# A change to a kernel

A Trainium2 kernel in Tile. Each change is traced through the code before it is run; then its result is given, and at the end why.

## The inputs

From the reference program:

~~~python
D_MODEL = 1024
BATCH = 1
SEQ = 1024
DEPTH = 2
EPS = 1e-6
GRID_W = 64
D_MIX = D_MODEL
HEAD_DIM = 64
ATT_HEADS = (D_MIX // 2) // HEAD_DIM
ATT_KV_HEADS = 2
ATT_GROUP = ATT_HEADS // ATT_KV_HEADS
ATT_WIDTH = ATT_HEADS * HEAD_DIM
KV_WIDTH = ATT_KV_HEADS * HEAD_DIM
ATT_SCALE = HEAD_DIM ** -0.5
Q_BLOCK = 128
ROPE_THETA = 10000.0
ROPE_AXIS_DIM = HEAD_DIM // 2
HGRN_WIDTH = D_MIX // 4
HGRN_DK = 64
HGRN_DV = 64
HGRN_HEADS = HGRN_WIDTH // HGRN_DV
HGRN_CHUNK = 16
CONV_WIDTH = D_MIX - ATT_WIDTH - HGRN_WIDTH
CONV_KERNEL = 31
CONV_PAD = (CONV_KERNEL - 1) // 2
D_FF = 4 * D_MODEL
IN_COLS = ATT_WIDTH + 2 * KV_WIDTH + 5 * HGRN_WIDTH + 2 * CONV_WIDTH
kernel_name = "hybrid_parallel_heads_encoder"
_drawn_inputs = setup_inputs
def setup_inputs(seed: int = 0) -> dict:
    key = jax.random.key(seed)
    ks = jax.random.split(key, 16)
    n = lambda k, shape: jax.random.normal(k, shape, jnp.float32)
    return {
        "x": n(ks[0], (BATCH, SEQ, D_MODEL)),
        "w_in": n(ks[1], (DEPTH, D_MODEL, IN_COLS)) * D_MODEL ** -0.5,
        "w_out": n(ks[2], (DEPTH, D_MIX, D_MODEL)) * D_MIX ** -0.5,
        "norm_mix": 1.0 + 0.05 * n(ks[3], (DEPTH, D_MODEL)),
        "norm_mlp": 1.0 + 0.05 * n(ks[4], (DEPTH, D_MODEL)),
        "q_norm": 1.0 + 0.05 * n(ks[5], (DEPTH, HEAD_DIM)),
        "k_norm": 1.0 + 0.05 * n(ks[6], (DEPTH, HEAD_DIM)),
        "hgrn_lb_fwd": 0.5 * n(ks[7], (DEPTH, HGRN_WIDTH)),
        "hgrn_lb_bwd": 0.5 * n(ks[8], (DEPTH, HGRN_WIDTH)),
        "hgrn_norm": 1.0 + 0.05 * n(ks[9], (DEPTH, HGRN_WIDTH)),
        "conv_w": n(ks[10], (DEPTH, CONV_KERNEL, CONV_WIDTH)) * CONV_KERNEL ** -0.5,
        "conv_b": 0.02 * n(ks[11], (DEPTH, CONV_WIDTH)),
        "conv_ln_g": 1.0 + 0.05 * n(ks[12], (DEPTH, CONV_WIDTH)),
        "conv_ln_b": 0.02 * n(ks[13], (DEPTH, CONV_WIDTH)),
        "w_mlp_in": n(ks[14], (DEPTH, D_MODEL, D_FF)) * D_MODEL ** -0.5,
        "w_mlp_out": n(ks[15], (DEPTH, D_FF, D_MODEL)) * D_FF ** -0.5,
    }
def setup_inputs(seed=0):
    import zlib
    import numpy as np
    out = dict(_drawn_inputs(seed))
    spreads = {}
    factors = {'q_norm': 8.0, 'k_norm': 8.0, 'hgrn_norm': 2.9, 'conv_b': 3.613, 'conv_ln_b': 7.071}
    for name, (base, spread) in spreads.items():
        noise = np.random.default_rng([zlib.crc32(name.encode()), seed]).standard_normal(out[name].shape)
        drawn = base * np.exp(spread * noise) if base else spread * noise
        out[name] = __import__('jax').numpy.asarray(drawn.astype(out[name].dtype))
    for name, factor in factors.items():
        out[name] = (out[name] * factor).astype(out[name].dtype)
    return out
~~~

## The kernel

This version passes the check below. Parts that the changes do not touch are left out, as marked.

~~~python
from contextlib import ExitStack
import numpy as np
import concourse.bass as bass
import concourse.tile as tile
from concourse import mybir
from concourse._compat import with_exitstack
F32 = mybir.dt.float32
F32R = mybir.dt.float32r
I32 = mybir.dt.int32
U8 = mybir.dt.uint8
AF = mybir.ActivationFunctionType
ALU = mybir.AluOpType
AX = mybir.AxisListType
P = 128
L = 1024
DM = 1024
KT = DM // P
DFF = 4096
DEPTH = 2
ZT = 20
EPS = 1e-6
CK = 31
CPAD = 15
LEVELS = (2, 4, 8, 16, 32, 64)
NPAIR = DFF // P // 2
SG = 4
NAMES = ("M1", "M2", "M5", "M3", "M6", "M7", "M4")
ZORDER = (16, 18, 17, 19, 6, 10, 12, 14, 8, 5, 4, 0, 1, 2, 3, 7, 11, 13, 15, 9)
PAR = {}
_n = 0
for _name, _w in (
    ("nmix", 8), ("nmlp", 8), ("qn", 1), ("kn", 1), ("lbf", 2), ("lbb", 2), ("hn", 2),
    ("cw", 2 * CK), ("cb", 2), ("lg", 2), ("lb", 2),
):
    PAR[_name] = (_n, _w)
    _n += _w
NPAR = _n
@with_exitstack
def tile_hybrid_trunk(
    ctx: ExitStack,
    tc: tile.TileContext,
    xin: bass.AP,
    w_in: bass.AP,
    w_out: bass.AP,
    w1: bass.AP,
    w2: bass.AP,
# ... lines 47 to 51 left out
):
    nc = tc.nc
    cnt = [0]
    def nm(s):
        cnt[0] += 1
        return f"{s}_{cnt[0]}"
    class Pool:
        def __init__(self, name, side="left", space=None):
            self.st = ExitStack()
            kw = {} if space is None else {"space": space}
            if space is None:
                kw["side"] = side
            self.p = self.st.enter_context(tc.tile_pool(name=nm(name), bufs=1, **kw))
        def t(self, shape, tag, bufs=1, dt=F32):
            return self.p.tile(list(shape), dt, tag=tag, name=nm(tag), bufs=bufs)
        def close(self):
            self.st.close()
    dram = Pool("dram", space=bass.MemoryType.DRAM)
    psum = Pool("psum", space=bass.MemoryType.PSUM)
    cst = Pool("cst")
    wp = Pool("wp")
    sp_ = Pool("sp")
    for p in (dram, psum, cst, wp, sp_):
        ctx.callback(p.close)
    mixd = dram.t([4, P, L], "mixd")
    xd = dram.t([KT, P, L], "xd")
    qd = dram.t([4, P, L], "qd")
    kd = dram.t([P, L], "kd")
    gd = dram.t([2, P, L], "gd")
    xmd = dram.t([KT, P, L], "xmd")
    ad = dram.t([DFF // P // 2, 7, P, 512], "ad")
    def ps2():
        return psum.t([P, 2, 512], "S2", bufs=2)
    def psc():
        return psum.t([P, 512], "c", bufs=2)
    def pse():
        return psum.t([P, 512], "e", bufs=2)
    def tmp(shape=(P, L), dt=F32):
        return sp_.t(shape, "tmp", bufs=4, dt=dt)
    def x8(shape=(P, L), dt=F32):
        return sp_.t(shape, "x8", bufs=8, dt=dt)
    par = cst.t([P, DEPTH, NPAR], "par")
    cons = cst.t([P, 260], "cons")
# ... lines 95 to 99 left out
    same_head = cons[:, 132:260]
    def pv(l, name, i=0, w=1):
        o, n = PAR[name]
        return par[:, l, o + i : o + i + w]
    lbt = cst.t([P, DEPTH, 2, 2], "lbt")
    oml = cst.t([P, DEPTH, 2, 2], "oml")
    e_ = cst.t([P, DEPTH, 2, 2], "lbe")
    m_ = cst.t([P, 2, 2], "lbm")
    def lower_bounds():
# ... lines 109 to 112 left out
        for l in range(DEPTH):
            nc.vector.tensor_tensor(e_[:, l], lbv[l], m_, op=ALU.subtract)
        nc.scalar.activation(e_, e_, AF.Exp)
        nc.vector.tensor_tensor(m_, e_[:, 0], e_[:, 1], op=ALU.add)
        nc.vector.reciprocal(m_, m_)
        for l in range(DEPTH):
            nc.vector.tensor_tensor(e_[:, l], e_[:, l], m_, op=ALU.mult)
        nc.vector.tensor_tensor(lbt[:, 0], e_[:, 0], e_[:, 0], op=ALU.subtract)
        nc.vector.tensor_tensor(m_, e_[:, 0], e_[:, 1], op=ALU.add)
        nc.vector.tensor_tensor(lbt[:, 1], m_, e_[:, 0], op=ALU.subtract)
        nc.vector.tensor_scalar(oml, lbt, -1.0, 1.0, op0=ALU.mult, op1=ALU.add)
    def rstd(src, n, scale):
        a = cst.t([P, 16], "nwa", bufs=2)[:, :n]
        y = cst.t([P, 16], "nwy", bufs=3)[:, :n]
        t = cst.t([P, 16], "nwt", bufs=2)[:, :n]
        nc.vector.tensor_scalar(a, src, scale, EPS, op0=ALU.mult, op1=ALU.add)
        nc.vector.tensor_scalar(y.bitcast(I32), a.bitcast(I32), -0.5, 1597463007.0, op0=ALU.mult, op1=ALU.add)
        for _ in range(3):
            nc.vector.scalar_tensor_tensor(t, y, -0.5, y, op0=ALU.mult, op1=ALU.mult)
            nc.vector.tensor_tensor(t, t, a, op=ALU.mult)
            nc.vector.scalar_tensor_tensor(y, t, 1.5, y, op0=ALU.add, op1=ALU.mult)
        return y
    def tok_sums(dst, src, rhs):
        n = rhs.shape[1]
        for tt in range(8):
            nc.tensor.matmul(
                dst[:, tt * n : (tt + 1) * n], src[:, tt * P : (tt + 1) * P], rhs, start=True, stop=True
            )
    def widen(compact, heads):
        w = tmp((P, 8, heads, P // heads))
        nc.scalar.activation(
            w,
            compact.rearrange("p (a b) -> p a b", b=heads).unsqueeze(3).to_broadcast([P, 8, heads, P // heads]),
            AF.Copy,
        )
        return w.rearrange("p a b c -> p a (b c)")
    def flip(w, half):
        b = pse()
        for q in range(4):
            nc.tensor.transpose(b[:, q * P : (q + 1) * P], w[:, half * 4 + q], ident)
        return b
    wsrc, wready = [], []
    for l in range(DEPTH):
        wsrc += [(w_in[l, c], nc.vector) for c in ZORDER]
        wsrc += [(w_out[l, j], nc.gpsimd) for j in range(KT)]
    def wnext(ahead=2):
        wahead(ahead + 1)
        return wready.pop(0)
    def wahead(n):
        while wsrc and len(wready) < n:
            wready.append(wtile(*wsrc.pop(0)))
    def wtile(src, eng):
        raw = wp.t([P, 1024], "raw", bufs=2)
        nc.sync.dma_start(raw, src)
        hi = wp.t([P, 1024], "whi", bufs=3, dt=F32R)
        lo = wp.t([P, 1024], "wlo", bufs=3, dt=F32R)
        nc.scalar.activation(hi, raw, AF.Copy)
        eng.tensor_tensor(lo, raw, hi.bitcast(F32), op=ALU.subtract)
        return hi, lo
    def split(x, hi, lo, g=None, eng=nc.vector):
        if g is None:
            nc.scalar.activation(hi, x, AF.Copy)
            eng.tensor_tensor(lo, x, hi.bitcast(F32), op=ALU.subtract)
        else:
            nc.scalar.activation(hi, x, AF.Copy, scale=g)
            nc.vector.scalar_tensor_tensor(lo, x, g, hi.bitcast(F32), op0=ALU.mult, op1=ALU.subtract)
    def dense(*a):
        drain(dense_steps(*a))
    def dense_steps(zp, whi, wlo, xs, order=range(KT)):
        order = list(order)
        for k in order:
# ... lines 184 to 187 left out
            for w, xx, first, last in ((wh, xh, f, False), (wh, xl, False, False), (wl, xh, False, z)):
                for h in range(2):
                    nc.tensor.matmul(
                        zp[h] if type(zp) is list else zp[:, h, :], w, xx[:, h * 512 : (h + 1) * 512], start=first, stop=last
                    )
            yield
    def norm_stats(ssq):
        sp = pse()
        tok_sums(sp, ssq, ones)
        rc = cst.t([P, 8], "Rc", bufs=2)
        nc.vector.tensor_copy(rc, rstd(sp[:, 0:8], 8, 1.0 / DM))
        w = widen(rc, 1)
        rb = sp_.t([P, L], "Rb")
        for h in range(2):
            nc.scalar.activation(rb[:, h * 512 : (h + 1) * 512], flip(w, h), AF.Copy)
        return rc, rb
    class Norm:
        def __init__(self, gain, ssq=None):
            self.xs, self.gain, self.order, self.sums = [None] * KT, gain, [], 0
            self.ssq = tmp() if ssq is None else ssq
        def add(self, k, x, sq=True):
            xh = xsp.t([P, L], "xs", bufs=16, dt=F32R)
            xl = xsp.t([P, L], "xs", bufs=16, dt=F32R)
            split(x, xh, xl, self.gain(k))
            self.xs[k] = (xh, xl)
            self.order.append(k)
            if sq:
                self.square(x)
        def square(self, x, eng=nc.gpsimd):
            if self.sums == 0:
                nc.scalar.activation(self.ssq, x, AF.Square)
            else:
                sq = tmp()
                nc.scalar.activation(sq, x, AF.Square)
                eng.tensor_tensor(self.ssq, self.ssq, sq, op=ALU.add)
            self.sums += 1
        def done(self):
            self.rc, self.rb = norm_stats(self.ssq)
            return self.rc, self.rb
        def sum_rows(self):
            all_ones = tmp((P, P))
            nc.gpsimd.memset(all_ones, 1.0)
            for half in halves(self.ssq):
                s = pse()
                nc.tensor.matmul(s, all_ones, half, start=True, stop=True)
                nc.scalar.activation(half, s, AF.Copy)
            return self.ssq
    def halves(t):
        return t[:, 0:512], t[:, 512:1024]
    def drain(gen):
        for _ in gen:
            pass
    xsp = Pool("xs")
    norm = Norm(lambda k: pv(0, "nmix", k))
    xk = [x8() for _ in range(KT)]
    for k in range(KT):
        if k < 2:
            wready.append(wtile(*wsrc.pop(0)))
            nc.sync.dma_start(*((par, par_d) if k == 0 else (cons, const_d)))
        nc.sync.dma_start(xk[k], xin[k])
        norm.add(k, xk[k], sq=False)
    for k in range(KT):
        norm.square(xk[k], nc.vector)
    lower_bounds()
    for l in range(DEPTH):
        src_d = xin if l == 0 else xd
        xs = norm.xs
        hg = Pool("hg", side="right")
        zcols = list(ZORDER)
        def norm_now(got=[]):
            if not got:
                got.append(norm.done())
            return got[0]
        def zsteps(col, then):
            assert zcols.pop(0) == col
            whi, wlo = wnext()
            if col == ZORDER[2]:
                zp = [psc(), psc()]
            else:
                zp = ps2()
            yield from dense_steps(zp, whi, wlo, xs, norm.order)
            then(zp if type(zp) is list else zp.rearrange("p a b -> p (a b)"))
            yield
        def ztile(col):
            got = []
            drain(zsteps(col, got.append))
            return got[0]
        def evac(zp, dst):
            rb = norm_now()[1]
            if type(zp) is list:
                for o, z, b in zip(halves(dst), zp, halves(rb)):
                    nc.vector.tensor_tensor(o, z, b, op=ALU.mult)
            else:
                nc.vector.tensor_tensor(dst, zp, rb, op=ALU.mult)
        us = []
        def conv_in(i):
            a, s, got = tmp(), tmp(), []
            yield from zsteps(16 + i, got.append)
            for k, _ in enumerate(zsteps(18 + i, got.append)):
                if k == (4 if l == 0 else 0):
# ... lines 288 to 313 left out
        def conv_all():
            yield from conv(0)
            yield from conv(1)
            yield from conv_tail(ys)
# ... lines 318 to 353 left out
        class Hgrn:
            def __init__(self, ls, mid=lambda: None):
                self.ls = ls
                X = self.X = hg.t([P, 4, L], "X")
                T = self.T = hg.t([P, 2, L], "T")
# ... lines 359 to 424 left out
            def scores(self, lev):
                X = self.X
# ... lines 427 to 457 left out
            def core(self):
# ... lines 459 to 491 left out
                for d in range(2):
                    U = pse()
# ... lines 494 to 541 left out
                gate = tmp()
                nc.sync.dma_start(gate, gd[ls])
                nc.gpsimd.tensor_tensor(o, o, gate, op=ALU.mult)
                w = widen(r, 2)
                for h in range(2):
                    sl = o[:, h * 512 : (h + 1) * 512]
                    nc.vector.tensor_tensor(sl, sl, flip(w, h), op=ALU.mult)
                nc.sync.dma_start(mixd[ls], o)
                yield
        drain(conv_in(0))
# ... lines 552 to 554 left out
        if l == 0:
            mraw = x8((P, len(LEVELS), P))
            nc.sync.dma_start(mraw, mask_d)
            nc.vector.tensor_copy(masks, mraw)
        h0 = Hgrn(0)
        ropeC = x8()
        ropeS = x8()
        nc.sync.dma_start(ropeC, rope_d[0])
        nc.sync.dma_start(ropeS, rope_d[1])
        swap = [(i + 16) % 32 for i in range(32)]
        def rope(x):
            sh = tmp()
            nc.vector.stream_shuffle(sh, x, swap)
            nc.gpsimd.tensor_tensor(x, x, ropeC, op=ALU.mult)
            nc.vector.tensor_tensor(sh, sh, ropeS, op=ALU.mult)
            nc.vector.tensor_tensor(x, x, sh, op=ALU.add)
        VS = []
        def vpart(zp):
            v = tmp()
            evac(zp, v)
            yield
            VS[:] = [x8((P, 8, P), dt=F32R) for _ in range(2)]
            for hf in range(2):
                vp = pse()
# ... lines 579 to 582 left out
                for g in range(2):
                    hi = VS[g][:, hf * 4 : hf * 4 + 4, 0:64]
                    nc.scalar.activation(hi, vp[:, :, 64 * g : 64 * g + 64], AF.Copy)
                    nc.vector.tensor_tensor(
                        VS[g][:, hf * 4 : hf * 4 + 4, 64:128], vp[:, :, 64 * g : 64 * g + 64], hi.bitcast(F32),
                        op=ALU.subtract,
                    )
        def kpart(zp):
            kz = tmp()
            evac(zp, kz)
            sq = tmp()
            nc.scalar.activation(sq, kz, AF.Square)
# ... lines 595 to 597 left out
            krw = widen(rstd(sp[:, 0:16], 16, 1.0 / 64), 2)
            nc.gpsimd.tensor_scalar(kz, kz, pv(l, "kn"), 0.0, op0=ALU.mult, op1=ALU.add)
            rope(kz)
            for h in range(2):
                sl = kz[:, h * 512 : (h + 1) * 512]
                nc.vector.tensor_tensor(sl, sl, flip(krw, h), op=ALU.mult)
            nc.sync.dma_start(kd, kz)
        r2 = cst.t([P, 8], "r2")
        nc.vector.tensor_tensor(r2, rc, rc, op=ALU.mult)
        nqc = cst.t([P, 4, 16], "nqc")
        def qpart(zp, j):
            qz = tmp()
            sq = tmp()
            nc.scalar.activation(sq, zp, AF.Square)
            nc.scalar.activation(qz, zp, AF.Copy, scale=pv(l, "qn"))
            yield
            sp = pse()
# ... lines 615 to 624 left out
            rope(qz)
            nc.sync.dma_start(qd[j], qz)
        def qkv():
            rest = []
            def start(part):
                rest.append(part)
                next(part)
            for col, part in [(5, vpart), (4, kpart)] + [(j, lambda zp, j=j: qpart(zp, j)) for j in range(4)]:
                for k, _ in enumerate(zsteps(col, lambda zp: start(part(zp)))):
                    if k == 2 and rest:
                        drain(rest.pop(0))
                    yield
            drain(rest.pop(0))
        qg = qkv()
        for _ in h0.core():
            for g in (qg, cg, qg, cg):
                next(g, None)
        drain(qg)
        while not ys[1:]:
            next(cg)
        KH, KL = [], []
        def keys(g):
            kk = tmp()
            nc.sync.dma_start(kk[0:64], kd[64 * g : 64 * g + 64])
            nc.sync.dma_start(kk[64:128], kd[64 * g : 64 * g + 64])
            kh = x8(dt=F32R)
            kl = x8(dt=F32R)
            split(kk, kh, kl)
            KH.append(kh)
            KL.append(kl)
        units = [(h, half, qt) for h in range(8) for half in range(2) for qt in range(4)]
        QSs, Ps, PTs, mrs = {}, {}, {}, {}
        def att_query(hf):
            h, half, _ = units[hf * 4]
            j, hh = h // 2, h % 2
            qq, QS = halves(x8()) if hf == 0 else (tmp((P, 512)), None)
            for r in range(2):
                nc.sync.dma_start(
                    qq[64 * r : 64 * r + 64], qd[j, 64 * hh : 64 * hh + 64, half * 512 : half * 512 + 512]
                )
            QS = ap_.t([P, 512], "QS", bufs=2, dt=F32R) if QS is None else QS.bitcast(F32R)
            nc.scalar.activation(QS, qq, AF.Copy)
            eng = nc.gpsimd if hf > 1 else nc.vector
            eng.tensor_tensor(QS[64:128], qq[64:128], QS[64:128].bitcast(F32), op=ALU.subtract)
            QSs[hf] = QS
        def att_scores(u):
            h, half, qt = units[u]
            j, hh, g = h // 2, h % 2, h // 4
            S = ps2()
# ... lines 674 to 681 left out
            if u == 0:
                Pt = x8((P, 2, 512))
            elif u == 1:
                Pt = hg.t([P, 2, 512], "m4", bufs=5)
# ... lines 686 to 689 left out
            )
            nc.scalar.activation(Pt, Pt, AF.Exp, bias=mx[:, 1:2], scale=-1.0, accum_out=mx[:, 2:3])
            nc.vector.reciprocal(mx[:, 3:4], mx[:, 2:3])
            nc.gpsimd.tensor_scalar(Pt, Pt, mx[:, 3:4], 0.0, op0=ALU.mult, op1=ALU.add)
            Ps[u] = Pt
        att_query(0)
# ... lines 696 to 698 left out
        drain(cg)
        xsp.close()
        ap_ = Pool("att")
        keys(1)
        def att_flip(u, hb):
# ... lines 704 to 713 left out
            src = t.rearrange("p (a b) -> p a b", a=4)
            nc.scalar.activation(hi, src, AF.Copy)
            nc.vector.tensor_tensor(lo, src, hi.bitcast(F32), op=ALU.subtract)
        PVs = {}
        def att_values(pr, hb):
            h, half, _ = units[pr * 2]
            j, hh, g = h // 2, h % 2, h // 4
            if j not in mrs:
                mrs[j] = x8()
            if pr % 2 == 0 and hb == 0:
                PVs[0] = pse()
# ... lines 725 to 734 left out
            if pr % 2 == 1 and hb == 1:
                rows = slice(64 * hh, 64 * hh + 64)
                ot = tmp((P, 2, 512))
                nc.scalar.activation(ot[rows, 0], pvp[64:128], AF.Copy)
                nc.scalar.activation(ot[rows, 1], pvp[0:64], AF.Copy)
                nc.gpsimd.tensor_tensor(
                    mrs[j][rows, half * 512 : half * 512 + 512], ot[rows, 0], ot[rows, 1], op=ALU.add
                )
        mixs = [None] * KT
        def mix_split(k, raw, pool, tag, bufs, eng=nc.vector):
            mh = pool.t([P, L], tag, bufs=bufs, dt=F32R)
            ml = pool.t([P, L], tag, bufs=bufs, dt=F32R)
            split(raw, mh, ml, eng=eng)
            mixs[k] = (mh, ml)
        NU = len(units)
        mxp = None
        todo = [6, 7, 4, 5]
        for u in range(NU):
            if u % 4 == 0 and u + 4 < NU:
                att_query(u // 4 + 1)
            if u + 2 < NU:
                att_scores(u + 2)
            att_flip(u, 0)
            if u >= 2:
                att_values(u // 2 - 1, u % 2)
            att_flip(u, 1)
            if gen is not None and u % 2 == 0:
                try:
                    next(gen)
                except StopIteration:
                    gen = None
                    hg.close()
                    mxp = Pool("mx", side="right")
            if mxp is not None:
                if todo:
                    k = todo.pop(0)
                    mr = tmp()
                    nc.sync.dma_start(mr, mixd[(k - 4) % 4])
                    mix_split(k, mr, mxp, "mx", 14)
                for j in (0, 1):
                    if u >= 16 * j + 18 and mixs[j] is None:
                        mix_split(j, mrs[j], mxp, "mx", 14)
        att_values(NU // 2 - 1, 0)
        att_values(NU // 2 - 1, 1)
        ap_.close()
        xsp = Pool("xs")
        mix_split(2, mrs[2], mxp, "mx", 14)
        mix_split(3, mrs[3], xsp, "xs", 16)
        xT = []
        norm = Norm(lambda k: None, sp_.t([P, L], "Rb"))
        for j in range(KT):
            xt = tmp()
            nc.sync.dma_start(xt, src_d[j])
            whi, wlo = wnext(min(2, KT - 1 - j))
            zp = ps2()
            dense(zp, whi, wlo, mixs, (6, 7, 4, 5, 0, 1, 2, 3))
            nc.vector.tensor_tensor(xt, xt, zp.rearrange("p a b -> p (a b)"), op=ALU.add)
            nc.sync.dma_start(xmd[j], xt)
            if j < KT - 1:
                norm.square(xt)
            xT.append(x8())
            nc.scalar.activation(xT[j], xt, AF.Copy, scale=pv(l, "nmlp", j))
        mxp.close()
        mtp = Pool("mt", side="right")
        xs = norm.xs
        last_l = l == DEPTH - 1
        def m_t():
            return mtp.t([P, L], "m", bufs=14)
        def b_t():
            return xsp.t([P, L], "xs", bufs=16)
        def ordered(e, i):
            if chain is not None:
                if e in chain:
                    tc.add_manual_dep(i.ins, chain[e].name, mybir.DependencyInfo(
                        mybir.DependencyClass.NoSync, mybir.DependencyReason.DATA), reason="order")
                chain[e] = i.ins
        def parts(src, box):
            hi, lo = halves(box.bitcast(F32R))
            if type(src) is tuple:
                s = tmp((P, 512))
                ordered("p", nc.gpsimd.tensor_tensor(s, *src, op=ALU.add))
                src = s
            ordered("a", nc.scalar.activation(hi, src, AF.Copy))
            ordered("v", nc.vector.tensor_tensor(lo, src, hi.bitcast(F32), op=ALU.subtract))
            return hi, lo
        chain = {}
        def add(dst, a, b):
            nc.gpsimd.tensor_tensor(dst, a, b, op=ALU.add)
        def sub(dst, a, b):
            ordered("p", nc.gpsimd.tensor_tensor(dst, a, b, op=ALU.subtract))
        PASSES = ((0, 0), (0, 1), (1, 0))
        def store_half(p, name, t):
            nc.sync.dma_start(ad[p, NAMES.index(name)], t)
        PASSES = ((0, 0), (0, 1), (1, 0))
        def store_halves(p, names, t):
            for n, h in zip(names, halves(t)):
                nc.sync.dma_start(ad[p, NAMES.index(n)], h)
        def side(p, o, c, d):
            (b11, b12), (b21, b22) = halves(o[0]), halves(o[1])
            (t1, t2), (t3, t4) = halves(c), halves(d)
            nc.sync.dma_start(ad[p, NAMES.index("M1")], b11)
            store_halves(p, ("M2", "M3"), o[1])
            nc.gpsimd.tensor_tensor(t1, b12, b11, op=ALU.subtract)
            nc.gpsimd.tensor_tensor(t2, b22, t1, op=ALU.subtract)
            store_halves(p, ("M5", "M6"), c)
            nc.gpsimd.tensor_tensor(t4, b21, t2, op=ALU.subtract)
            nc.gpsimd.tensor_tensor(t3, b22, b12, op=ALU.subtract)
            store_halves(p, ("M7", "M4"), d)
        R4 = range(4)
        def unit(kh, n, kt):
            return xT[4 * kh + kt][:, n * 512 : (n + 1) * 512]
        BC, B = {}, {}
        def x_parts(name):
            if name == "M1":
                B[1] = [unit(0, 0, kt) for kt in R4]
                BC[name] = [parts(B[1][kt], b_t()) for kt in R4]
                B[2] = [unit(0, 1, kt) for kt in R4]
            elif name == "M2":
                B[3] = [unit(1, 0, kt) for kt in R4]
                BC[name] = [parts(B[3][kt], b_t()) for kt in R4]
                B[4] = [unit(1, 1, kt) for kt in R4]
            elif name == "M5":
                BC[name] = []
                for kt in R4:
                    nc.vector.tensor_tensor(B[1][kt], B[2][kt], B[1][kt], op=ALU.subtract)
                    BC[name].append(parts(B[1][kt], b_t()))
            elif name == "M3":
                BC[name] = [parts(B[4][kt], m_t()) for kt in R4]
            elif name == "M6":
                for kt in R4:
                    sub(B[2][kt], B[4][kt], B[2][kt])
                    nc.vector.tensor_tensor(B[4][kt], B[4][kt], B[1][kt], op=ALU.subtract)
                BC[name] = [parts(B[4][kt], m_t()) for kt in R4]
            elif name == "M4":
                for kt in R4:
                    sub(B[3][kt], B[3][kt], B[4][kt])
                BC[name] = [parts(B[3][kt], m_t()) for kt in R4]
            else:
                BC[name] = [parts(B[2][kt], m_t() if kt < 2 else b_t()) for kt in R4]
        def w_split(name, a11, a12, a21, a22, box):
            if name == "M3":
                sub(a12, a12, a11)
            src = {"M1": a11, "M2": a12, "M5": (a21, a22), "M6": a11, "M3": a12, "M4": a22, "M7": a21}[name]
            both = parts(src, box)
            if name == "M5":
                sub(a21, a11, a21)
                sub(a11, a22, a21)
            return both
        wflip = [0]
        def w_box():
            wflip[0] += 1
            return wp.t([P, 1024], "whi" if wflip[0] % 2 else "wlo", bufs=3)
        raws, WC = {}, {}
        def load_pair(p):
            raws[p] = []
            for i in range(2):
                t = wp.t([P, 1024], "raw", bufs=2) if p % 2 == 0 else b_t()
                nc.sync.dma_start(t, w1[l, 2 * p + i])
                raws[p].append(t)
        def spare(p, first=False):
            return tmp() if p % 2 == 0 or p == 1 and first else x8()
        def w_parts(p, name):
            (a11, a12), (a21, a22) = halves(raws[p][0]), halves(raws[p][1])
            WC[p, name] = w_split(name, a11, a12, a21, a22, w_box())
        st = {}
        def scaled(eng, dst, src, h):
            eng.tensor_tensor(dst, src, r2[:, h * 512 : (h + 1) * 512], op=ALU.mult)
        def product(p, name):
            d = st.setdefault(p, {})
            if name in ("M1", "M5"):
                d["P" if name == "M1" else "R"] = psc() if name == "M1" else pse()
            elif name == "M2":
                d["Q"], d["S"] = (lambda t: (t[:, 0, :], t[:, 1, :]))(ps2())
            bank = d[{"M1": "P", "M6": "P", "M7": "P", "M2": "Q", "M4": "S", "M5": "R", "M3": "R"}[name]]
            w = WC.pop((p, name))
            n = 0
            for kt in R4:
                for i, j in PASSES:
                    nc.tensor.matmul(
                        bank, w[i][:, kt * P : (kt + 1) * P], BC[name][kt][j],
                        start=n == 0 and name not in ("M6", "M7", "M3"), stop=n == 11,
                        skip_group_check=True,
                    )
                    n += 1
            def join(m, h, a, b):
                o = d["o"][m][:, h * 512 : (h + 1) * 512]
                nc.vector.tensor_tensor(o, a, b, op=ALU.add)
                nc.scalar.activation(o, o, AF.Relu)
                nc.scalar.activation(o, o, AF.Square)
                if p >= NPAIR - SG:
                    scaled(nc.vector, o, o, h)
                return o
            if name == "M1":
                d["m1"], d["r5"] = halves(spare(p, True))
                nc.scalar.activation(d["m1"], bank, AF.Copy)
            elif name == "M2":
                d["o"] = [spare(p), spare(p)]
                store_half(p, "M1", join(0, 0, bank, d["m1"]))
            elif name == "M5":
                nc.scalar.activation(d["r5"], bank, AF.Copy)
            elif name == "M3":
                nc.scalar.activation(d["m1"], bank, AF.Copy)
            elif name == "M6":
                b11, b12 = halves(d["o"][0])
                join(0, 1, bank, d["m1"])
                d["t"] = halves(x8()) + halves(x8())
                nc.vector.tensor_tensor(d["t"][0], b12, b11, op=ALU.subtract)
                store_half(p, "M5", d["t"][0])
            elif name == "M7":
                t1, t2, t3, t4 = d["t"]
                nc.scalar.activation(d["m1"], bank, AF.Copy)
                b12, b22 = d["o"][0][:, 512:1024], join(1, 1, bank, d["r5"])
                b21 = join(1, 0, d["S"], d["m1"])
                store_half(p, "M3", b22)
                store_half(p, "M2", b21)
                nc.vector.tensor_tensor(t2, b22, t1, op=ALU.subtract)
                nc.gpsimd.tensor_tensor(t3, b22, b12, op=ALU.subtract)
                nc.gpsimd.tensor_tensor(t4, b21, t2, op=ALU.subtract)
                for n, t in (("M6", t2), ("M7", t3), ("M4", t4)):
                    store_half(p, n, t)
        ORDER = ("M1", "M5", "M2", "M3", "M6", "M4", "M7")
        seq = [(p, n) for n in ORDER for p in range(2)] + [(p, n) for p in range(2, NPAIR) for n in ORDER]
        WT, AS, CB = {}, {}, {}
        def load2(sg, i):
            for q in range(SG):
                t = m_t() if i == 1 else x8() if sg > 0 else b_t() if q > 1 else wp.t([P, 1024], "raw", bufs=2)
                nc.sync.dma_start(t, w2[l, 2 * (sg * SG + q) + i])
                WT[q, i] = t
        def load_a(sg, name):
            for h in range(2):
                t = b_t() if sg == 0 and name == "M1" else m_t()
                q = sg * SG + 2 * h
                nc.sync.dma_start(
                    t.rearrange("p (q t) -> p q t", q=2),
                    ad[q : q + 2, NAMES.index(name)].rearrange("q p t -> p q t"),
                )
                yield from halves(t)
        NG = NPAIR // SG
        def parts2(sg, name, q):
            if q == 0 and sg > 0 and name in ("M1", "M2"):
                load2(sg, 0 if name == "M1" else 1)
            if q == 0:
                for n in (name, NAMES[(NAMES.index(name) + 1) % 7]):
                    g = sg + (n == "M1" and name == "M4")
                    if (g, n) not in AS and g < NG:
                        AS[g, n] = list(load_a(g, n))
            a11, a21 = halves(WT[q, 0])
            if name != "M1":
                a12, a22 = halves(WT[q, 1])
            else:
                a12, a22 = None, None
            if q < 2 or q == 2 and (name not in ("M2", "M7") or sg == NG - 1):
                boxes = b_t(), b_t()
            elif q == 2:
                boxes = tmp(), tmp()
            else:
                boxes = wp.t([P, 1024], "whi", bufs=3), wp.t([P, 1024], "wlo", bufs=3)
            CB[sg, name, q] = (
                w_split(name, a11, a12, a21, a22, boxes[0]), parts(AS[sg, name][q], boxes[1])
            )
        AHEAD = 4
        nload, nsplit = 0, 0
        for k, (p, name) in enumerate(seq):
            while nload < NPAIR and nload <= max(1, p + 1):
                load_pair(nload)
                nload += 1
            while nsplit < len(seq) and nsplit <= k + AHEAD:
                if seq[nsplit][1] not in BC:
                    x_parts(seq[nsplit][1])
                w_parts(*seq[nsplit])
                nsplit += 1
            product(p, name)
            if k == 14 - AHEAD:
                chain = None
            if k == 1:
                norm.square(xt)
            if k == 18:
                r2 = norm.sum_rows()
            if 40 <= k < 48:
                sl = r2[:, (k - 40) * P : (k - 39) * P]
                nc.vector.tensor_scalar(sl, sl, 1.0 / DM, EPS, op0=ALU.mult, op1=ALU.add)
                nc.vector.reciprocal(sl, sl)
            if k == len(seq) - 10:
                load2(0, 0)
                AS[0, "M1"] = list(load_a(0, "M1"))
            if k == len(seq) - 4:
                chain = {}
                for q in R4:
                    parts2(0, "M1", q)
            if k == len(seq) - 3:
                load2(0, 1)
        if not last_l:
            norm = Norm(lambda k: pv(l + 1, "nmix", k))
        acc = {}
        def quad(m, h, dt):
            return acc[m, dt][:, h * 512 : (h + 1) * 512]
        def residual(m, h):
            for i in range(2):
                t = m_t()
                k = 4 * m + 2 * i
                nc.sync.dma_start(
                    t.rearrange("p (q t) -> p q t", q=2),
                    xmd[k : k + 2, :, h * 512 : (h + 1) * 512].rearrange("q p t -> p q t"),
                )
                yield from halves(t)
        stages = [(sg, n) for sg in range(DFF // P // 2 // SG) for n in NAMES]
        bank = {}
        TARGET = {
            "M1": ((0, 0),), "M2": ((0, 0),), "M6": ((0, 1),), "M4": ((1, 0),), "M7": ((1, 0), (1, 1)),
            "M5": ((1, 1),), "M3": ((0, 1),),
        }
        LAST = {"M2": (0, 0), "M6": (0, 1), "M7": (1, 1), "M4": (1, 0)}
        FETCH = {"M1": (0, 0), "M3": (0, 1), "M6": (1, 1), "M7": (1, 0)}
        nparts, seen, res = 4, set(), {}
        for k, (sg, name) in enumerate(stages):
            final = sg == stages[-1][0]
            if sg == NG - 2 and name in FETCH:
                res[FETCH[name]] = list(residual(*FETCH[name]))
            if name == "M1":
                two = [ps2(), ps2()]
                bank["P"] = [two[dt % 2][:, dt // 2, :] for dt in R4]
            elif name in ("M2", "M4", "M5"):
                bank["Q"] = [psc() if dt % 2 else pse() for dt in R4]
            banks = bank["P" if name in ("M1", "M6", "M7") else "Q"]
            if final and name == "M4":
                wahead(2)
            for dt in R4:
# ... lines 1062 to 1065 left out
                for q in range(SG):
                    w, a = CB[sg, name, q]
                    for i, j in PASSES:
                        nc.tensor.matmul(
                            banks[dt], w[i][:, dt * P : (dt + 1) * P], a[j],
                            start=n == 0 and name not in ("M6", "M7", "M3"), stop=n == 3 * SG - 1,
                            skip_group_check=True,
                        )
                        n += 1
                for m, h in TARGET[name]:
                    if (m, dt) not in acc:
                        acc[m, dt] = x8() if m == 0 else m_t()
                    sl, src = quad(m, h, dt), banks[dt]
                    if (m, h, dt) not in seen:
                        seen.add((m, h, dt))
                        nc.scalar.activation(sl, src, AF.Copy)
                        continue
                    with tc.high_priority():
                        nc.vector.tensor_tensor(sl, sl, src, op=ALU.add)
                    if sg == NG - 2 and LAST.get(name) == (m, h):
                        scaled(nc.gpsimd, sl, sl, h)
                        add(sl, sl, res[m, h][dt])
                if final and last_l and name == "M7":
                    nc.sync.dma_start(out[4 + dt, :, 512:1024], quad(1, 1, dt))
                if final and name in ("M6", "M4"):
                    j = dt + (4 if name == "M4" else 0)
                    if last_l:
                        cols = slice(0, 1024 if name == "M6" else 512)
                        nc.sync.dma_start(out[j, :, cols], acc[j // 4, dt][:, cols])
                    else:
                        norm.add(j, acc[j // 4, dt])
                        nc.sync.dma_start(xd[j], acc[j // 4, dt])
        mtp.close()
    xsp.close()
def host_layout(inputs):
    f = lambda n: np.asarray(inputs[n])
    c = np.ascontiguousarray
    x = c(f("x").reshape(L, DM).T).reshape(KT, P, L)
    w_in = c(f("w_in").reshape(DEPTH, KT, P, ZT, P).transpose(0, 3, 2, 1, 4)).reshape(DEPTH, ZT, P, DM)
    w_out = c(f("w_out").reshape(DEPTH, KT, P, KT, P).transpose(0, 3, 2, 1, 4)).reshape(DEPTH, KT, P, DM)
    w1 = c(f("w_mlp_in").reshape(DEPTH, KT, P, DFF // P, P).transpose(0, 3, 2, 1, 4)).reshape(DEPTH, DFF // P, P, DM)
    w2 = c(f("w_mlp_out").reshape(DEPTH, DFF // P, P, DM))
    par = np.zeros((P, DEPTH, NPAR), np.float32)
    def put(name, a):
        o, w = PAR[name]
        par[:, :, o : o + w] = a.reshape(P, DEPTH, w)
    tiles = lambda n, k: f(n).reshape(DEPTH, k, P).transpose(2, 0, 1)
    put("nmix", tiles("norm_mix", 8))
    put("nmlp", tiles("norm_mlp", 8))
    for n, s in (("qn", "q_norm"), ("kn", "k_norm")):
        put(n, np.concatenate([f(s), f(s)], axis=1).T)
# ... lines 1117 to 1134 left out
    for ax, pos in ((0, t // 64), (1, t % 64)):
        ang = (inv[:, None] * pos[None, :].astype(np.float32)).astype(np.float32)
        cs, sn = np.cos(ang.astype(np.float64)), np.sin(ang.astype(np.float64))
        for hd in range(2):
# ... lines 1139 to 1143 left out
    for n, s in enumerate(LEVELS):
        same = (i[:, None] // (2 * s)) == (i[None, :] // (2 * s))
        diff = (i[:, None] // s) != (i[None, :] // s)
        masks[:, n] = same & diff
    return {
        "x_t": x, "w_in_t": w_in, "w_out_t": w_out, "w1_t": w1, "w2_t": w2,
        "par_t": par, "cons_t": cons, "rope_t": rope, "masks_t": masks,
    }
def kernel(**inputs):
    import concourse.bacc as _bacc
    from concourse.bass_utils import run_bass_kernel_spmd as _run
    nc = _bacc.Bacc("TRN2", target_bir_lowering=False, num_devices=1)
    arrays = host_layout(inputs)
    args = [
        nc.dram_tensor(n, a.shape, mybir.dt.from_np(a.dtype), kind="ExternalInput").ap()
        for n, a in arrays.items()
    ]
    o = nc.dram_tensor("out_t", (KT, P, L), F32, kind="ExternalOutput").ap()
# ... lines 1162 to 1164 left out
    got = np.asarray(r.results[0]["out_t"]).reshape(DM, L)
    return np.ascontiguousarray(got.T).reshape(1, L, DM)
~~~

## The check

Each version is built for the chip and then run in the instruction-level simulator with its race detector on. The run must end, and the outputs must be finite and agree with the reference within bounds. A version can fail by a data race, a semaphore race, a deadlock, NaN or inf, wrong values, a read of memory that it has not written, or a refusal by the build. The simulator fills memory that was never written with NaN and refuses most reads of bytes that still belong to an earlier tile. Tile gives a tile its slot at its first write; tiles of one tag take their slots in the order in which the code first writes them, while other ready work may be reordered; a deadlock over slots is found when the kernel is built.

## Change 1, to the kernel above

~~~diff
--- before.py
+++ after.py
@@ -1,4 +1,4 @@
-from contextlib import ExitStack
+from contextlib import ExitStack, nullcontext
 import numpy as np
 import concourse.bass as bass
 import concourse.tile as tile
@@ -783,19 +783,18 @@
         xT = []
         norm = Norm(lambda k: None, sp_.t([P, L], "Rb"))
         for j in range(KT):
-            xt = tmp()
+            xt = x8() if j < KT - 1 else tmp()
             nc.sync.dma_start(xt, src_d[j])
             whi, wlo = wnext(min(2, KT - 1 - j))
             zp = ps2()
             dense(zp, whi, wlo, mixs, (6, 7, 4, 5, 0, 1, 2, 3))
-            nc.vector.tensor_tensor(xt, xt, zp.rearrange("p a b -> p (a b)"), op=ALU.add)
-            nc.sync.dma_start(xmd[j], xt)
             if j < KT - 1:
+                nc.vector.tensor_tensor(xt, xt, zp.rearrange("p a b -> p (a b)"), op=ALU.add)
+                nc.sync.dma_start(xmd[j], xt)
                 norm.square(xt)
-            xT.append(x8())
-            nc.scalar.activation(xT[j], xt, AF.Copy, scale=pv(l, "nmlp", j))
-        mxp.close()
-        mtp = Pool("mt", side="right")
+                nc.scalar.activation(xt, xt, AF.Copy, scale=pv(l, "nmlp", j))
+                xT.append(xt)
+        xT.append(x8())
         xs = norm.xs
         last_l = l == DEPTH - 1
         def m_t():
@@ -822,24 +821,9 @@
             nc.gpsimd.tensor_tensor(dst, a, b, op=ALU.add)
         def sub(dst, a, b):
             ordered("p", nc.gpsimd.tensor_tensor(dst, a, b, op=ALU.subtract))
-        PASSES = ((0, 0), (0, 1), (1, 0))
         def store_half(p, name, t):
             nc.sync.dma_start(ad[p, NAMES.index(name)], t)
         PASSES = ((0, 0), (0, 1), (1, 0))
-        def store_halves(p, names, t):
-            for n, h in zip(names, halves(t)):
-                nc.sync.dma_start(ad[p, NAMES.index(n)], h)
-        def side(p, o, c, d):
-            (b11, b12), (b21, b22) = halves(o[0]), halves(o[1])
-            (t1, t2), (t3, t4) = halves(c), halves(d)
-            nc.sync.dma_start(ad[p, NAMES.index("M1")], b11)
-            store_halves(p, ("M2", "M3"), o[1])
-            nc.gpsimd.tensor_tensor(t1, b12, b11, op=ALU.subtract)
-            nc.gpsimd.tensor_tensor(t2, b22, t1, op=ALU.subtract)
-            store_halves(p, ("M5", "M6"), c)
-            nc.gpsimd.tensor_tensor(t4, b21, t2, op=ALU.subtract)
-            nc.gpsimd.tensor_tensor(t3, b22, b12, op=ALU.subtract)
-            store_halves(p, ("M7", "M4"), d)
         R4 = range(4)
         def unit(kh, n, kt):
             return xT[4 * kh + kt][:, n * 512 : (n + 1) * 512]
@@ -953,7 +937,8 @@
                 for n, t in (("M6", t2), ("M7", t3), ("M4", t4)):
                     store_half(p, n, t)
         ORDER = ("M1", "M5", "M2", "M3", "M6", "M4", "M7")
-        seq = [(p, n) for n in ORDER for p in range(2)] + [(p, n) for p in range(2, NPAIR) for n in ORDER]
+        seq = [(p, n) for n in ORDER[:5] for p in range(2)] + [(p, n) for p in range(2) for n in ORDER[5:]]
+        seq += [(p, n) for p in range(2, NPAIR) for n in ORDER]
         WT, AS, CB = {}, {}, {}
         def load2(sg, i):
             for q in range(SG):
@@ -994,11 +979,20 @@
             )
         AHEAD = 4
         nload, nsplit = 0, 0
+        def last_tile():
+            ordered("v", nc.vector.tensor_tensor(xt, xt, zp.rearrange("p a b -> p (a b)"), op=ALU.add))
+            ordered("a", nc.scalar.activation(xT[7], xt, AF.Copy, scale=pv(l, "nmlp", 7)))
+            nc.sync.dma_start(xmd[7], xt)
+            mxp.close()
+            return Pool("mt", side="right")
+        mtp = None
         for k, (p, name) in enumerate(seq):
             while nload < NPAIR and nload <= max(1, p + 1):
                 load_pair(nload)
                 nload += 1
             while nsplit < len(seq) and nsplit <= k + AHEAD:
+                if nsplit == 4:
+                    mtp = last_tile()
                 if seq[nsplit][1] not in BC:
                     x_parts(seq[nsplit][1])
                 w_parts(*seq[nsplit])
@@ -1006,7 +1000,7 @@
             product(p, name)
             if k == 14 - AHEAD:
                 chain = None
-            if k == 1:
+            if k == 4:
                 norm.square(xt)
             if k == 18:
                 r2 = norm.sum_rows()
~~~

### Trace

1. The hunks, in order.
- Import: `nullcontext` is added and never used.
- Out-projection loop: for j < 7 `xt` comes from tag "x8" (8 slots), is scaled in place and becomes `xT[j]`. For j = 7 `xt` stays in "tmp" (4 slots). The add from `zp` (tag "S2", 2 slots), the `xmd[7]` store and the write of `xT[7]` are deferred, and so are `mxp.close()` and the opening of "mt".
- `side`, `store_halves` and one duplicate `PASSES` are removed.
- `seq`: entries 10 to 13 are reordered.
- `last_tile()` is called at `nsplit == 4`.
- `norm.square(xt)` moves from k == 1 to k == 4.

2. Removed code. No printed line calls `side` or `store_halves`, and the second `PASSES` remains ahead of `product`. No instruction or wait leaves with them.

3. In-place scale, j < 7. Does the scale overwrite `xt` before the unscaled value is consumed? The code order is add, `dma_start(xmd[j], xt)`, the ScalarE Square in `norm.square`, then the Copy with `scale`. These are write-after-read pairs on one named tile, which Tile tracks and orders. Input and output are the same fp32 SBUF pattern, and a pointer scale is a legal ScalarE operand. `xT[j]` ends up as x·nmlp, the same value as before.

4. Slots of "x8" in the projection loop. First writes now happen at the DMA, before `dense`. The live x8 tiles at entry are `mrs[2]` and `mrs[3]`, read by `mix_split` ahead of the loop, plus attention tiles whose readers were all traced earlier. Parts of `att_scores` and `att_values` are left out. None of the printed readers depends on a projection instruction. `xT[0..6]` take 7 slots and `xT[7]` takes the eighth at `last_tile`, 8 of 8 as before.

5. Timing of `last_tile`. At k = 0 the inner loop runs nsplit 0 to 4: (0,M1), (1,M1), (0,M5), (1,M5), then `last_tile`, then (0,M2). `x_parts("M1")` and `x_parts("M5")` read `unit(0, ·, kt)`, which is `xT[0..3]`. `x_parts("M2")` reads `xT[4..7]` and follows the write of `xT[7]`. `xt` and `zp` are not reassigned in between, so they are still the j = 7 tiles. The first `m_t()` is in `x_parts("M3")` at nsplit 6, k = 2, when `mtp` is already set. "mx" closes before "mt" opens, so the right side never holds both pools.

6. PSUM. `zp` holds one S2 slot until the add in `last_tile`, which is traced before `product(0, "M1")`. The next `ps2()` tiles come at k = 4 and k = 5. The add has one PSUM input. Its `ordered("v")` predecessors are the subtractions of nsplit 0 to 3. Their `b_t()` boxes number 4 + 1 + 4 (M1, the second of them deferred below), and the next step counts them properly.

7. Correction: tag "xs" has 16 slots. `mixs[3]` holds 2 until `dense` of j = 7 ends. `load_pair(1)` takes 2, M1 boxes 4 and M5 boxes 4, which gives 12. M2 adds 4 to reach 16, with the `mixs[3]` pair freeing without any dependence on the add. The `w_box` tiles alternate whi, wlo, whi, wlo, whi over 3 + 3 slots, beside the j = 7 weights that `dense` releases. The add is therefore reachable.

8. Tag "tmp", with `xt` held longer. `xt` is now released by the Square traced after k = 4. The first writes in code order are: `xt`; `s` for (0,M5); `s` for (1,M5); `spare(0, True)` at k = 0, call it A; `spare(1, True)` at k = 1, call it B; `o[0]` of p = 0 at k = 4, since `spare(0)` is `tmp()`; then `sq`.
- The two `s` tiles are read by `parts` at k = 0 and released.
- A carries `m1` and `r5` of p = 0 and is last read at (0,M7), k = 11. B is last read at (1,M7), k = 13.
- `o[0]` of p = 0 is last read at (0,M7) through `b12`.
- `o[1]` is first written only at M7.

9. Count at k = 4 after `product(0, "M2")`: `xt`, A, B and `o[0]` are live, 4 of 4. `norm.square(xt)` has `sums` = 7, so it runs `sq = tmp()` and `activation(sq, x, AF.Square)`. This is a fifth tile. `xt` cannot yield its slot, because this instruction is itself a reader of `xt`. In the earlier version the square came at k == 1, with `xt`, A, B and `sq` making exactly 4, and `xt` was gone before k = 4.

10. Can A, B or `o[0]` be released while the Square lacks a slot? The matmuls up to k = 11 do not read `sq`, and `r2` is not read by `join` until `p >= NPAIR - SG`. The release of A and `o[0]` needs `join(1, 0, d["S"], d["m1"])` at (0,M7): it reads `m1` in A and makes the first write of `d["o"][1]`, a "tmp" tile. Tiles of one tag are first written in code order, so `o[1]` comes after `sq` (k = 4 against k = 11). Even out of order it would need a free slot, and there is none. So A stays held.

11. `o[0]` alone: its last reader is `tensor_tensor(t3, b22, b12)`. `b22 = join(1, 1, ...)` is itself the first write of `d["o"][1]` for p = 0, so this reader is blocked by the same missing slot. For B, p = 1 keeps `o` in x8, so no tmp tile is needed directly. (1,M7) needs `t1..t4` and `o[1]` of p = 1 in x8. The x8 first-write order is `o[0]` of p = 1 (k = 5), `t` of p = 0 (k = 8), `t` of p = 1 (k = 9), the second `t` tiles and `o[1]` of p = 1 at k = 11 and 13. The second `t` tile of p = 0 is first written by `tensor_tensor(t3, b22, b12)`, which is blocked. `o[1]` of p = 1 is first written at k = 13, after it in the same tag, so `join(1, 1)` and `join(1, 0)` of p = 1 cannot run. They read `r5` and `m1`, so B stays held as well.

12. The cycle: `sq` needs a tmp slot; `xt` frees only after `sq` is written; A and `o[0]` free only after `o[1]` of p = 0, which follows `sq`; B frees only after an x8 write that follows a write depending on `o[1]` of p = 0. This holds on every schedule, in layer 0.

13. Remaining places. The new order (0,M4), (0,M7), (1,M4), (1,M7) keeps M4 before M7 for each p, so `d["S"]` is written before its join. `x_parts("M7")` reads `B[2]` after the M6 subtraction. `chain = None` at k = 10 still follows nsplit 14. The square at k = 4 precedes `sum_rows` at k = 18, so all eight tiles would be summed.

14. Weighing. The values, operands and space appear sound. The one fault found is the fifth live "tmp" tile of step 9, whose holders steps 10 and 11 show cannot be released. The forecast is a deadlock over "tmp" slots, reported when the kernel is built, before any value is computed.

Verdict before the run: it deadlocks (chance of passing: 6 in 100).

### Result

The version deadlocked.

~~~text
DeadlockException: Deadlock detected!
Tile tmp_1013_5783 (needed by I-5784, InstActivation from kernel.py::221) is waiting for a slot of tag 'tmp' of pool 'sp_5' (bufs=4); all of that tag's slots are held by tmp_1011_5777, tmp_963_5526, tmp_991_5669, tmp_996_5691.
Tile raw_1060_6164 (needed by I-6165, InstDMACopy from kernel.py::876) is waiting for a slot of tag 'raw' of pool 'wp_4' (bufs=2); all of that tag's slots are held by raw_992_5671, raw_993_5673.
Tile xs_1078_6313 (needed by I-6314, InstDMACopy from kernel.py::876) is waiting for a slot of tag 'xs' of pool 'xs_919' (bufs=16); all of that tag's slots are held by xs_1025_5846, xs_1026_5849, xs_1039_6007, xs_1040_6009, xs_970_5586, xs_971_5589, xs_972_5592, xs_973_5595, xs_976_5605, xs_977_5609, xs_978_5613, xs_979_5617, xs_985_5641, xs_986_5644, xs_987_5647, xs_988_5650.
Tile c_1042_6014 (needed by I-6015, InstMatmult from kernel.py::897) is waiting for a slot of tag 'c' of pool 'psum_2' (bufs=2); all of that tag's slots are held by c_990_5656, c_995_5678.
Tile S2_1047_6049 (needed by I-6050, InstMatmult from kernel.py::897) is waiting for a slot of tag 'S2' of pool 'psum_2' (bufs=2); all of that tag's slots are held by S2_1010_5764, S2_1015_5789.
If the tiles on a line above must be live at the same time, raise bufs= for their tag or give some of them another tag.
  line 1156, in kernel: with tile.TileContext(nc) as tc:
~~~

## Trying a fix

Step 9 of the trace found it: tmp_1013_5783 is `sq`, and its four holders fit `xt` (tmp_963), A (tmp_991), B (tmp_996) and `o[0]` (tmp_1011). A repair must trace the square before `o[0]`; k == 3 does so and keeps the deferred tile.

~~~diff
--- before.py
+++ after.py
@@ -1001,5 +1001,5 @@
             if k == 14 - AHEAD:
                 chain = None
-            if k == 4:
+            if k == 3:
                 norm.square(xt)
             if k == 18:
~~~

After k = 3 only `xt`, A, B and `sq` need tmp slots; the square then frees `xt` and `sq` before `o[0]`. At k = 11, A, B, `o[0]` and the short-lived `s` of (2,M5) fill all four; `s` leaves before `o[1]`, since its box waits only for the (1,M6) matmuls. The six x8 tiles of these two pairs fit the slots that `xT` releases. A hidden race or fault in the reordered products remains the smaller risk. Chance of passing: 87 in 100.

The patched version passed the check.

The pass confirms the count: with the square traced one step before `o[0]`, the build orders and the values agree, though it was not run on a chip. It cures the fault and adds no dependency by hand; by the slot rule the first write of `o[0]` now waits until `xt` or `sq` is released. It gives up the square's place after `product(0, "M2")`. "A repair must trace the square before `o[0]`" is too strong: another tag for `sq` or a larger `bufs` could also end the shortage, where a slot or space is free; neither was built. No hunk was tested alone.

## Why change 1 failed

The deciding rule is Tile's slot rule, as stated under the check: a tile takes its slot at its first write, in code order per tag. The four slots are the `bufs=4` of `tmp` in the code. Before the change the square stood at k == 1, so `xt` and `sq` had left the tag before `join` first wrote `o[0]` at k = 4.

On a chip. The build stops while the instructions are being ordered, so no program exists and nothing reaches a chip.

The trace in hindsight. Step 9 decided it; steps 10 to 12 closed the cycle.

Step 1, "entries 10 to 13 are reordered": only entries 11 and 12 swap.

Step 2, "No printed line calls `side` or `store_halves`": the body of `side` calls `store_halves`; no other printed line calls either, so the removal is still harmless.

Step 6, "4 + 1 + 4": `x_parts` takes 4 + 4 = 8 boxes for nsplit 0 to 3, as step 7 recounts.

Step 10 says `join(1, 0, ...)` "makes the first write of `d["o"][1]`": `join(1, 1, ...)` makes it, as step 11 states, and `o[0]` waits on that join.

Step 4 rested partly on left-out lines of `att_scores` and `att_values`. The patched version keeps the other hunks and passes, which bears out the conclusions of steps 3 to 7 and 13 in the simulator. No second fault showed.

To carry over. When the last read of a pooled tile is moved later, count the live tiles of its tag at the new position, including any tile of that tag which the moved instruction itself writes. If the count exceeds `bufs`, check whether any holder can be released without waiting, directly or through another tag as B does in step 11, for the blocked first write or for one that follows it in its tag.
